# A change to a kernel

A Trainium2 kernel in Tile. Each change is traced through the code before it is run; then its result is given, and at the end why.

## The inputs

From the reference program:

~~~python
D_MODEL = 2048
BATCH = 1
SEQ = 256
DEPTH = 2
N_MIXERS = 2
N_SSD_LAYERS = (DEPTH + 1) // 2
N_DSA_LAYERS = DEPTH // 2
DN_ALPHA = (2.0 * DEPTH) ** 0.25
DN_BETA = (8.0 * DEPTH) ** -0.25
LN_EPS = 1e-5
RMS_EPS = 1e-6
SSD_EXPAND = 2
SSD_D_INNER = SSD_EXPAND * D_MODEL
SSD_HEAD_DIM = 64
SSD_N_HEADS = SSD_D_INNER // SSD_HEAD_DIM
SSD_N_GROUPS = 8
SSD_HEADS_PER_GROUP = SSD_N_HEADS // SSD_N_GROUPS
SSD_D_STATE = 128
SSD_D_CONV = 4
SSD_CHUNK = 256
SSD_CONV_DIM = SSD_D_INNER + 2 * SSD_N_GROUPS * SSD_D_STATE
SSD_IN_DIM = SSD_D_INNER + SSD_CONV_DIM + SSD_N_HEADS
SSD_NORM_GROUP = SSD_D_INNER // SSD_N_GROUPS
DSA_N_HEADS = 32
DSA_HEAD_DIM = 128
DSA_WIDTH = DSA_N_HEADS * DSA_HEAD_DIM
DSA_Q_RANK = 512
DSA_KV_RANK = 256
IDX_N_HEADS = 16
IDX_HEAD_DIM = 64
IDX_TOPK = 256
Q_BLOCK = 128
DSA_IN_DIM = DSA_Q_RANK + DSA_KV_RANK + IDX_HEAD_DIM + IDX_N_HEADS + DSA_WIDTH
kernel_name = 'hybrid_ssd_dsa_deepnorm'
~~~

The reference program's inputs, by name, type and shape:

~~~text
x: float32 [1, 256, 2048]
ssd_w_in: float32 [1, 2048, 10304]
ssd_conv_w: float32 [1, 4, 6144]
ssd_conv_b: float32 [1, 6144]
ssd_dt_bias: float32 [1, 64]
ssd_a_log: float32 [1, 64]
ssd_d_skip: float32 [1, 64]
ssd_norm_g: float32 [1, 4096]
ssd_w_out: float32 [1, 4096, 2048]
dsa_w_in: float32 [1, 2048, 4944]
dsa_q_norm_g: float32 [1, 512]
dsa_kv_norm_g: float32 [1, 256]
dsa_w_uq: float32 [1, 512, 4096]
dsa_w_uk: float32 [1, 32, 256, 128]
dsa_w_uv: float32 [1, 32, 256, 128]
dsa_w_idx_q: float32 [1, 512, 1024]
dsa_w_out: float32 [1, 4096, 2048]
ln_g: float32 [2, 2048]
ln_b: float32 [2, 2048]
~~~

## The kernel

This version passes the check below. Parts that the changes do not touch are left out, as marked.

~~~python
import math
from contextlib import ExitStack
import concourse.bass as bass
import concourse.tile as tile
from concourse import mybir
from concourse.masks import make_identity
from concourse._compat import with_exitstack
F32 = mybir.dt.float32
F32R = mybir.dt.float32r
I32 = mybir.dt.int32
AF = mybir.ActivationFunctionType
ALU = mybir.AluOpType
PSUM = bass.MemoryType.PSUM
P = 128
T = 256
D = 2048
KT = D // P
NG = 8
NH1 = 64
NH2 = 32
NIX = 16
ALPHA = 4.0 ** 0.25
LN_EPS = 1e-5
RMS_EPS = 1e-6
ATT_SCALE = 128.0 ** -0.5
BIG = 1.5e38
GONE = -3.4e38
MAGIC = 1597463007.0
# ... lines 29 to 32 left out
PC_CONV = 0
PC_NORM = 240
PC_SKIP = 272
PC_LNG = 304
PC_LNB = 320
PC_QG = 336
PC_KVG = 340
PC_N = 342
RAW = 4
SPLIT = 4
DT_AT = 2
ON_ACT = 1
EARLY = 8
HELD = 6
LAST = 8
AHEAD = 2
MOVING, FIRST8, OTHERS = range(3)
class Unit:
    def __init__(self, src, width, pe, use):
        self.src, self.width, self.pe, self.use = src, width, pe, use
class Stream:
    def __init__(self, nc, wraw, whi, wlo):
        self.nc, self.wraw, self.whi, self.wlo = nc, wraw, whi, wlo
        self.units, self.starts, self.active, self.behind = [], {}, [], []
        self.raws, self.parts, self.halfway = {}, {}, {}
        self.pos = self.ready = 0
        self.limit = 1 << 30
        self.homes = {}
    def add(self, src, width, pe, use):
        self.units.append(Unit(src, width, pe, use))
        return len(self.units) - 1
    def side(self, i, gen, behind=False):
        self.starts.setdefault(i, []).append((behind, gen))
    def load(self, i):
        if i < len(self.units):
            u = self.units[i]
            r = self.wraw.tile([P, 1024], F32, tag="raw", name=f"raw{i}")
            self.nc.sync.dma_start(r[:, :u.width], u.src)
            self.raws[i] = r
    def convert(self, i, eng, later=False):
        if i < len(self.units):
# ... lines 74 to 79 left out
            if len(l.shape) == 3:
                a, b = (t.rearrange("p (a b) -> p a b", a=4) for t in (a, b))
            else:
                l = l[:, :w]
            self.halfway[i] = (l, a, b)
        if not later:
            self.finish(i, eng)
    def places(self, i):
        if i in self.homes:
            pool, o = self.homes[i]
            return [pool.tile([P, 1088], F32R, tag=t, name=f"{t}{i}")[:, o:o + 1024]
                    for t in ("hi", "lo")]
        h = self.whi.tile([P, 1024], F32R, tag="hi", name=f"hi{i}")
        t = self.wlo.tile([P, 1088], F32R, tag="lo", name=f"lo{i}")
        use = self.units[i].use
        if use == FIRST8:
            return h, t.rearrange("p (a b) -> p a b", a=4)[:, :, 0:256]
        return h, t[:, 16:1040] if use == OTHERS else t[:, 0:1024]
    def finish(self, i, eng):
        if i in self.halfway:
            eng.tensor_sub(*self.halfway.pop(i))
        self.load(i + RAW)
    def start(self, i):
        assert i == self.ready
        self.convert(i, None, later=True)
        self.ready += 1
    def convert_to(self, end, eng=None):
        while self.ready < min(end, self.limit):
            self.convert(self.ready, eng or self.nc.vector)
            self.ready += 1
    def run(self, end):
        while self.pos < end:
            i = self.pos
            self.convert_to(i + SPLIT)
            self.units[i].pe(*self.parts.pop(i))
            for behind, (fn, *a) in self.starts.pop(i, []):
                (self.behind if behind else self.active).append(fn(*a))
            self.active = [g for g in self.active if next(g, self) is not self]
            self.behind = [g for g in self.behind if next(g, self) is not self]
            self.pos += 1
    def drain(self):
        for g in self.active + self.behind:
            for _ in g:
                pass
        self.active, self.behind = [], []
@with_exitstack
def trunk_kernel(ctx: ExitStack, tc: tile.TileContext, x, xt, w1, wdt, dtp, prm, wo1,
# ... lines 127 to 129 left out
    cpool = ctx.enter_context(tc.tile_pool(name="cpool", bufs=1))
    big = ctx.enter_context(tc.tile_pool(name="big", bufs=1))
    wraw = ctx.enter_context(tc.tile_pool(name="wraw", bufs=RAW))
    whi = ctx.enter_context(tc.tile_pool(name="whi", bufs=SPLIT))
    wlo = ctx.enter_context(tc.tile_pool(name="wlo", bufs=SPLIT))
    dram = ctx.enter_context(tc.tile_pool(name="dram", bufs=1, space=bass.MemoryType.DRAM))
    p_acc = ctx.enter_context(tc.tile_pool(name="p_acc", bufs=3, space=PSUM))
    p_y = ctx.enter_context(tc.tile_pool(name="p_y", bufs=2, space=PSUM))
    p_m = ctx.enter_context(tc.tile_pool(name="p_m", bufs=2, space=PSUM))
    p_s = ctx.enter_context(tc.tile_pool(name="p_s", bufs=1, space=PSUM))
    st = Stream(nc, wraw, whi, wlo)
    v = nc.vector
    def acc_tile(name):
        return p_acc.tile([P, 512], F32, tag="acc", name=name)
    def y_tile(name):
        return p_y.tile([P, 512], F32, tag="y", name=name)
    def m_tile(name):
        return p_m.tile([P, 512], F32, tag="m", name=name)
    def s_tile(name):
        return p_s.tile([P, 512], F32, tag="s", name=name)
    xT = big.tile([P, KT, 2 * T], F32R, tag="A", name="xT")
    scr = big.tile([P, 8192], F32, tag="C", name="scr")
    xr = scr[:, 0:4096].rearrange("p (k t) -> p k t", k=KT)
    w_dt = scr[:, 4096:5120].rearrange("p (k c) -> p k c", k=KT)
    par = cpool.tile([P, PC_N], F32, tag="par", name="par")
    convh = par[:, PC_CONV:PC_CONV + 240]
    dtb = cpool.tile([P, 2], F32, tag="dtb", name="dtb")
    ident = cpool.tile([P, P], F32, tag="ident", name="ident")
    make_identity(nc, ident)
    cmask = cpool.tile([P, 384], F32, tag="cmask", name="cmask")
# ... lines 160 to 163 left out
    sel = cpool.tile([P, 2, P], F32, tag="sel", name="sel")
# ... lines 165 to 167 left out
    yg = [big.tile([P, KT, 2 * T], F32R, tag="B", name="yg0"), None]
    def rsqrt(pool, dst, val, n, w, tag):
        t = pool.tile([n, w], F32, tag=tag, name=tag)
        v.tensor_scalar(dst.bitcast(I32), val.bitcast(I32), -0.5, MAGIC, op0=ALU.mult,
                        op1=ALU.add)
        for k in range(3):
            v.tensor_mul(t, dst, dst)
            v.scalar_tensor_tensor(t, t, -0.5, val, op0=ALU.mult, op1=ALU.mult)
            v.scalar_tensor_tensor(dst, t, 1.5, dst, op0=ALU.add, op1=ALU.mult)
    def rsqrt1_steps(dst, val, t):
        v.tensor_scalar(dst.bitcast(I32), val.bitcast(I32), -0.5, MAGIC1, op0=ALU.mult,
                        op1=ALU.add)
        for a in (A0, A1, A2):
            yield
            v.tensor_scalar(t, dst, dst, val, op0=ALU.mult, op1=ALU.mult)
            yield
            v.scalar_tensor_tensor(dst, t, -3.0 * a * a, dst, op0=ALU.add, op1=ALU.mult)
    def now(gen):
        for _ in gen:
            pass
    ssd = ExitStack()
    sp1 = ssd.enter_context(tc.tile_pool(name="sp1", bufs=1))
    sp2 = ssd.enter_context(tc.tile_pool(name="sp2", bufs=2))
    sp3 = ssd.enter_context(tc.tile_pool(name="sp3", bufs=3))
    acs_d = dram.tile([NH1, T], F32, tag="acs_d", name="acs_d")
    dtk = sp1.tile([P, 2, NH1], F32, tag="dtk", name="dtk")
    ask = sp1.tile([P, 2, NH1], F32, tag="ask", name="ask")
    p_dt = y_tile("p_dt")
    def small(k, n=P):
        return scr[:, 5120 + P * k:5120 + P * k + n]
    def dt_steps():
        x0, e, s, z, q, dtT = (small(k) for k in range(6))
        an = small(6, 1)
        da, acs = (scr[0:NH1, 6144 + T * k:6144 + T * (k + 1)] for k in range(2))
        nc.scalar.activation(x0, p_dt[:, 0:P], AF.Identity, bias=dtb[:, 0:1])
        nc.scalar.activation(an, dtb[:, 1:2], AF.Exp)
        v.scalar_tensor_tensor(e, x0, -1.0, x0, op0=ALU.mult, op1=ALU.min)
        v.tensor_scalar_mul(an, an, -1.0)
        nc.scalar.activation(e, e, AF.Exp)
        v.tensor_scalar_add(s, e, 2.0)
        v.reciprocal(z, s)
        yield
        v.tensor_mul(s, e, z)
        v.tensor_mul(z, s, s)
        v.tensor_scalar_mul(q, z, 1.0 / 17.0)
        yield
        for c in (15, 13, 11, 9, 7, 5, 3):
            v.scalar_tensor_tensor(q, q, 1.0 / c, z, op0=ALU.add, op1=ALU.mult)
            if c in (11, 5):
                yield
        yield
        v.scalar_tensor_tensor(q, q, 1.0, s, op0=ALU.add, op1=ALU.mult)
        v.tensor_scalar_max(x0, x0, 0.0)
        v.scalar_tensor_tensor(dtT, q, 2.0, x0, op0=ALU.mult, op1=ALU.add)
        for h in range(2):
            hs = slice(h * NH1, (h + 1) * NH1)
            v.tensor_scalar_mul(da[:, h * P:(h + 1) * P], dtT[hs, :], an[hs, :])
        v.tensor_tensor_scan(acs, da, da, 0.0, ALU.add, ALU.bypass)
        nc.gpsimd.dma_start(acs_d, acs)
        yield
        yield
        pt = m_tile("p_dtt")
        nc.tensor.transpose(pt[:, 0:P], dtT, ident)
        for h in range(2):
            o = P + h * NH1
            nc.tensor.transpose(pt[:, o:o + NH1], acs[:, h * P:(h + 1) * P],
                                ident[0:NH1, 0:NH1])
        yield
        v.tensor_copy(dtk.rearrange("p a b -> p (a b)"), pt[:, 0:128])
        v.tensor_copy(ask.rearrange("p a b -> p (a b)"), pt[:, 128:256])
        yield
        yg[1] = big.tile([P, KT, 2 * T], F32R, tag="C", name="yg1")
        yield
    def stream_w(half, cell, name, turn=True):
        def pe(h, l):
            if half == 0:
                cell["ps"] = acc_tile(name)
            ps, xs = cell["ps"], cell["x"][0]
            first, second = (1, 0) if half and turn else (0, 1)
            for lo in (first, second):
                for k in (0, 1, 6, 7, 4, 5, 2, 3) if lo and half == 0 else range(8):
                    kt, w = half * 8 + k, slice(k * P, (k + 1) * P)
                    last = half == 1 and lo == second and k == 7
                    if lo:
                        lw = l[:, w] if half else l[:, k // 2, k % 2 * P:(k % 2 + 1) * P]
                        nc.tensor.matmul(ps[:, 0:T], lw, xs[:, kt, 0:T], start=False,
                                         stop=last, skip_group_check=True)
                    else:
                        nc.tensor.matmul(ps, h[:, w], xs[:, kt, :], start=(kt == 0), stop=last,
                                         skip_group_check=True)
        return pe
    def halves(dst, ps, wait=True):
        nc.scalar.activation(dst, ps[:, T:2 * T], AF.Copy)
        if wait:
            yield
        v.tensor_add(dst, ps[:, 0:T], dst)
        yield
    G = [dict() for _ in range(NG)]
    MS = {}
    def conv_steps(g, kind, ci, cc, cell):
        ps = cell["ps"]
        acc = sp3.tile([P, T], F32, tag="cacc", name=f"ca{cc}")
        rw = sp3.tile([P, T], F32, tag="craw", name=f"cr{cc}")
        def w(k):
            return convh[:, cc * 5 + k:cc * 5 + k + 1]
        yield from halves(rw, ps)
        nc.scalar.activation(acc, rw, AF.Identity, scale=w(3), bias=w(4))
        yield
        for k in (2, 1, 0):
            d = 3 - k
            v.scalar_tensor_tensor(acc[:, d:], rw[:, :T - d], w(k), acc[:, d:],
                                   op0=ALU.mult, op1=ALU.add)
        yield
        nc.scalar.activation(rw, acc, AF.Tanh)
        yield
        if kind == "x":
            dst = sp2.tile([P, T], F32, tag="xs", name=f"xs{g}_{ci}", bufs=12)
        else:
            dst = sp1.tile([P, T], F32, tag=kind, name=f"{kind}{g}")
        v.scalar_tensor_tensor(dst, rw, 1.0, acc, op0=ALU.add, op1=ALU.mult)
        G[g][(kind, ci)] = dst
        yield
    def z_steps(g, ci, cell):
        ps = cell["ps"]
        zs = sp2.tile([P, T], F32, tag="zs", name=f"zs{g}_{ci}", bufs=4)
        yield from halves(zs, ps, wait=g * 4 + ci < NG * 4 - 2)
        th = sp3.tile([P, T], F32, tag="craw", name=f"zt{g}_{ci}")
        nc.scalar.activation(th, zs, AF.Tanh, scale=0.5)
        yield
        v.scalar_tensor_tensor(zs, th, 1.0, zs, op0=ALU.add, op1=ALU.mult)
        G[g][("z", ci)] = zs
        yield
    def cb_steps(g):
        pm = m_tile(f"cb{g}")
        b, c = G[g][("B", 0)], G[g][("C", 0)]
        nc.tensor.matmul(pm[:, 0:256], b[:, 0:P], c, start=True, stop=True)
        nc.tensor.matmul(pm[:, 256:384], b[:, P:T], c[:, P:T], start=True, stop=True)
        yield
        cm = sp2.tile([P, 384], F32, tag="cbm", name=f"cbm{g}")
        v.tensor_mul(cm, pm[:, 0:384], cmask)
        G[g]["cbm"] = cm
        yield
    def abc_steps(g, c):
        h = g * 8 + 2 * c
        a = sp3.tile([P, 2, T], F32, tag="abc", name=f"abc{h}")
        nc.gpsimd.dma_start(a, acs_d[h:h + 2, :].rearrange("(o h) t -> o h t", o=1)
                            .broadcast_to([P, 2, T]))
        G[g][("abc", c)] = a
        yield
    def m_steps(g, c):
        a = G[g].pop(("abc", c))
        es = []
        for k in range(2):
            hh = g * 8 + 2 * c + k
            e = sp3.tile([P, 384], F32, tag="E", name=f"E{hh}")
            for s, o in ((0, 0), (1, 256)):
                src, dst = a[:, k, s * P:T], e[:, o:o + T - s * P]
                if k < ON_ACT:
                    nc.scalar.activation(dst, src, AF.Relu, scale=-1.0, bias=ask[:, s, hh:hh + 1])
                else:
                    v.tensor_scalar(dst, src, ask[:, s, hh:hh + 1], 0.0,
                                    op0=ALU.subtract, op1=ALU.min)
            es.append(e)
        yield
        for k, e in enumerate(es):
            nc.scalar.activation(e, e, AF.Exp, scale=-1.0 if k < ON_ACT else 1.0)
        yield
        ms = []
        for k, e in enumerate(es):
            hh = g * 8 + 2 * c + k
            m = sp2.tile([P, 384], F32, tag="M", name=f"M{hh}", bufs=4)
            v.tensor_mul(m, e, G[g]["cbm"])
            ms.append(m)
        G[g][("M", c)] = ms
        yield
    def xst_steps(g, half):
        xsT = sp2.tile([P, 2, 2, P], F32, tag="xsT", name=f"xsT{g}_{half}")
        pm = m_tile(f"pxs{g}_{half}")
        for c in (0, 1):
            for s in (0, 1):
                o = (2 * s + c) * P
                nc.tensor.transpose(pm[:, o:o + P],
                                    G[g][("x", 2 * half + c)][:, s * P:(s + 1) * P], ident)
        yield
        h0 = g * 8 + 4 * half
        v.tensor_mul(xsT.rearrange("p s c (k q) -> p s (c k) q", k=2),
                     pm.rearrange("p (s h q) -> p s h q", s=2, h=4),
                     dtk[:, :, h0:h0 + 4].unsqueeze(3).broadcast_to([P, 2, 4, 64]))
        G[g][("xsT", half)] = xsT
        yield
    def y_steps(g, half):
        py = y_tile(f"y{g}_{half}")
        xsT = G[g][("xsT", half)]
        ms = [G[g].pop(("M", 2 * half + c)) for c in (0, 1)]
        for c in (0, 1):
            for s in (0, 1):
                ws = slice(s * 256, 256 + s * 128)
                for k in (0, 1):
                    ks = slice(64 * k, 64 * k + 64)
                    nc.tensor.matmul(py[ks, c * T + s * P:(c + 1) * T], xsT[:, s, c, ks],
                                     ms[c][k][:, ws], start=(c == 0 and s == 0),
                                     stop=(s == 1), skip_group_check=True)
        yield
        vts = [G[g][("x", 2 * half + c)] for c in (0, 1)]
        for c, vt in enumerate(vts):
            j = PC_SKIP + g * 4 + 2 * half + c
            v.scalar_tensor_tensor(vt, vt, par[:, j:j + 1], py[:, c * T:(c + 1) * T],
                                   op0=ALU.mult, op1=ALU.add)
            v.tensor_mul(vt, vt, G[g].pop(("z", 2 * half + c)))
        yield
        sqs = [sp2.tile([P, T], F32, tag="sq", name=f"sq{g}_{2 * half + c}", bufs=3)
               for c in (0, 1)]
        for vt, sq in zip(vts, sqs):
            nc.scalar.activation(sq, vt, AF.Square)
        yield
        if half == 0:
            nc.gpsimd.tensor_add(sqs[1], sqs[1], sqs[0])
            G[g]["sq"] = sqs[1]
            return
        for sq in sqs:
            nc.gpsimd.tensor_add(sq, sq, G[g].pop("sq"))
            G[g]["sq"] = sq
        yield
        yield
        yield
        b, k = divmod(g, 2)
        if k == 0:
            MS[b] = s_tile(f"ms{b}")
        nc.tensor.matmul(MS[b][:, 0:T], sel[:, k, :], sq, start=(k == 0), stop=(k == 1))
        yield
    def norm_steps(b):
        ms = sp1.tile([2, T], F32, tag="ms", name=f"msv{b}")
        nc.scalar.activation(ms, MS[b][0:2, 0:T], AF.Copy)
        md, rd = (dram.tile([2, T], F32, tag=t, name=f"{t}{b}") for t in ("ms_d", "rs_d"))
        nc.gpsimd.dma_start(md, ms)
        col = sp1.tile([P, 4], F32, tag="col", name=f"col{b}")
        rcl = sp1.tile([P, 4], F32, tag="rcl", name=f"rcl{b}")
        nc.gpsimd.dma_start(col, md.rearrange("g (q j) -> (g q) j", j=4))
        yield
        yield
        yield
        v.tensor_scalar_add(col, col, 4.0 * RMS_EPS)
        rsqrt(sp1, rcl, col, P, 4, "rq")
        nc.gpsimd.dma_start(rd.rearrange("g (q j) -> (g q) j", j=4), rcl)
        rb = sp1.tile([P, 2, T], F32, tag="rb", name=f"rbs{b}")
        nc.gpsimd.dma_start(rb, rd.rearrange("(o g) t -> o g t", o=1).broadcast_to([P, 2, T]))
        yield
        yield
        yield
        fts = {}
        for c in range(10):
            if c > 1:
                cc = 8 * b + c - 2
                dst = yg[cc // 16][:, cc % 16, :]
                v.tensor_sub(dst[:, T:2 * T], fts.pop(c - 2), dst[:, 0:T].bitcast(F32))
            if 0 < c < 9:
                cc = 8 * b + c - 1
                nc.scalar.activation(yg[cc // 16][:, cc % 16, 0:T], fts[c - 1], AF.Copy)
            if c < 8:
                g, cc = 2 * b + c // 4, 8 * b + c
                ft = fts[c] = sp3.tile([P, T], F32, tag="yf", name=f"yf{cc}")
                v.scalar_tensor_tensor(ft, G[g].pop(("x", c % 4)),
                                       par[:, PC_NORM + cc:PC_NORM + cc + 1],
                                       rb[:, c // 4, :], op0=ALU.mult, op1=ALU.mult)
            yield
            if b < 3:
                yield
    xcell = [xT]
    for g in range(NG):
        for kind, n in (("B", 1), ("C", 1), ("x", 4), ("z", 4)):
            for ci in range(n):
                cell = {"x": xcell}
                for half in range(2):
                    k = len(st.units)
                    i = st.add(w1[k], 1024, stream_w(half, cell, f"acc{k}", turn=k > 1),
                               OTHERS if half else FIRST8)
                if kind == "z":
                    st.side(i, (z_steps, g, ci, cell))
                else:
                    cc = {"x": g * 4 + ci, "B": 32 + g, "C": 40 + g}[kind]
                    st.side(i, (conv_steps, g, kind, ci, cc, cell))
    n_ssd = len(st.units)
    def out_proj(arr, act, name, evac, lead, tail, hold):
        cells = [{} for _ in range(4)]
        def mm(n, kb, h, l, half, part=None, cols=(0, 512), first=0):
            c0, c1 = cols
            ps = cells[n]["ps"][half][:, c0:c1] if part is None else part
            for k in range(2):
                kk = kb * 2 + k
                a = act[kk // 16][:, kk % 16, :]
                ah = a[:, half * P:(half + 1) * P]
                al = a[:, T + half * P:T + (half + 1) * P]
                hs, ls = h[:, k * 512 + c0:k * 512 + c1], l[:, k * 512 + c0:k * 512 + c1]
                nc.tensor.matmul(ps, ah, hs, start=(kk == 2 * first), stop=False)
                nc.tensor.matmul(ps, ah, ls, start=False, stop=False)
                nc.tensor.matmul(ps, al, hs, start=False, stop=(kk == 31))
        held = []
        def unit(n, kb):
            def pe(h, l):
                if kb == 0:
                    mk = (acc_tile, y_tile)[n % 2]
                    cells[n]["ps"] = [mk(f"{name}{n}_{j}") for j in range(2)]
                mm(n, kb, h, l, 0)
                if n == 3 and kb >= 16 - hold:
                    held.append((n, kb, h, l))
                    if kb == 15:
                        tail(cells[n], held, mm)
                else:
                    mm(n, kb, h, l, 1)
            i = st.add(arr[n * 16 + kb], 1024, pe, MOVING)
            if kb == 15 and n < 3:
                for half in range(2):
                    st.side(i, (evac, n, half, cells[n]))
        for n in (0, 1):
            for kb in range(lead):
                unit(n, kb)
        for n in (0, 1):
            for kb in range(lead, 16):
                unit(n, kb)
        for n in (2, 3):
            for kb in range(16):
                unit(n, kb)
    L = {}
    def residual(n, half, cell):
        cs = slice(n * 512, (n + 1) * 512)
        rr = L["r"][:, half, cs]
        v.scalar_tensor_tensor(rr, L["x"][:, half, cs], ALPHA, cell["ps"][half],
                               op0=ALU.mult, op1=ALU.add)
        for k in range(2):
            v.bn_stats(L["st"][:, half, 2 * n + k, :], rr[:, k * T:(k + 1) * T])
        yield
    out_proj(wo1, yg, "o1_", residual, 12, lambda *a: L["tail1"](*a), HELD)
    n_o1 = len(st.units)
    st.limit = n_o1 + AHEAD
    st.side(DT_AT, (dt_steps,))
    for g in range(NG):
        u = 20 * g
        gap = 5 if g < 7 else 2
        st.side(u + 9, (cb_steps, g))
        st.side(u + 13, (xst_steps, g, 0))
        st.side(u + 18 + (g == NG - 1), (xst_steps, g, 1))
        for c in range(4):
            st.side(max(u + 5 + gap * c, 9 + c), (abc_steps, g, c))
            st.side(u + 13 + gap * c, (m_steps, g, c))
            if c % 2:
                st.side(u + 18 + max(gap * c, 2 * c), (y_steps, g, c // 2))
        if g % 2:
            st.side(u + 18 + gap * 3 + 7, (norm_steps, g // 2), behind=g < NG - 1)
    def load_x(a, b):
        nc.sync.dma_start(xr[:, a:b, :], xt[:, a:b, :])
    def split_x(a, b):
        nc.scalar.activation(xT[:, a:b, 0:T], xr[:, a:b, :], AF.Copy)
        v.tensor_sub(xT[:, a:b, T:2 * T], xr[:, a:b, :], xT[:, a:b, 0:T].bitcast(F32))
    zero = scr[:, 7168:7425]
    v.memset(zero, 0.0)
    nc.scalar.activation(zero[:, 256:257], zero[:, 256:257], AF.Copy)
    for _ in range(14):
        nc.tensor.matmul(p_dt[:, 256:512], zero[:, 0:P], zero[:, 0:256], start=True, stop=True)
    load_x(0, 4)
    load_x(4, 8)
    st.load(0)
    nc.sync.dma_start(w_dt, wdt)
    load_x(8, 12)
    load_x(12, 16)
    nc.sync.dma_start(par, prm)
    for h in (0, NH1):
        nc.sync.dma_start(dtb[h:h + NH1, :], dtp)
    for i in range(1, RAW):
        st.load(i)
    split_x(0, 4)
    split_x(4, 8)
    st.convert_to(1)
    split_x(8, 12)
    split_x(12, 16)
    st.run(1)
    for kt in range(KT):
        for h in range(2):
            nc.tensor.matmul(p_dt[h * NH1:(h + 1) * NH1, 0:P], w_dt[:, kt, :],
                             xr[:, kt, h * P:(h + 1) * P], start=(kt == 0),
                             stop=(kt == KT - 1), skip_group_check=True)
    v.tensor_scalar_mul(convh, convh, 0.5)
    st.run(n_ssd + 27)
    ssd.close()
    d1 = ctx.enter_context(tc.tile_pool(name="d1", bufs=1))
    between = ExitStack()
    wmore = between.enter_context(tc.tile_pool(name="wmore", bufs=6))
    for i in (-2, -1, 0, 1, 2, 3, 8, 9):
        st.homes[n_o1 + i] = wmore, 56
    rx = big.tile([P, 4, D], F32, tag="A", name="rx")
    L["r"], L["x"] = rx[:, 0:2, :], rx[:, 2:4, :]
    x1f = [rx[:, 2 + k, 0:512].rearrange("p (j t) -> p j t", j=4) for k in range(2)]
    L["st"] = d1.tile([P, 2, 8, 6], F32, tag="st", name="st1")
    for n in range(2):
        cs = slice(n * 1024, (n + 1) * 1024)
        nc.gpsimd.dma_start(L["x"][:, :, cs], x[:, cs].rearrange("(h p) c -> p h c", p=P))
    x1_d = dram.tile([P, 2, D], F32, tag="x1_d", name="x1_d")
    def ln_stats(half):
        mv, rs, ve, t = (d1.tile([P, k], F32, tag=f"{t}{half}", name=f"{t}{half}")
                         for t, k in (("mv", 2), ("rs", 1), ("ve", 1), ("t", 1)))
        v.bn_aggr(mv, L["st"][:, half].rearrange("p a b -> p (a b)"))
        v.tensor_scalar_add(ve, mv[:, 1:2], LN_EPS)
        return mv, rs, rsqrt1_steps(rs, ve, t)
    X1 = []
    def stream_tok(kb, width, cell, name, held=None):
        def mm(kb, h, l, half):
            ps = cell["ps"][half][:, 0:width]
            for k in range(2):
                kt = kb * 2 + k
                ah = X1[0][:, kt, half * P:(half + 1) * P]
                al = X1[0][:, kt, T + half * P:T + (half + 1) * P]
                hs, ls = h[:, k * width:(k + 1) * width], l[:, k * width:(k + 1) * width]
                nc.tensor.matmul(ps, ah, hs, start=(kt == 0), stop=False)
                nc.tensor.matmul(ps, ah, ls, start=False, stop=False)
                nc.tensor.matmul(ps, al, hs, start=False, stop=(kt == 15))
        def pe(h, l):
            if kb == 0:
                cell["ps"] = [acc_tile(f"{name}{j}") for j in range(2)]
            mm(kb, h, l, 0)
            if held is None:
                mm(kb, h, l, 1)
                return
            held.append((kb, h, l))
            L["early"](kb)
            if len(held) == EARLY:
                for a in held:
                    mm(*a, 1)
                st.limit = 1 << 30
                st.convert_to(n_o1 + EARLY + 4)
        return pe
    GT = {}
    def gate_steps(h, cell):
        ps, d2 = cell["ps"], L["d2"]
        if h < 16:
            g = A["gates"][h]
        else:
            g = d2.tile([P, T], F32, tag="gate", name=f"gate{h}", bufs=7)
        yield from halves(g, ps)
        th = d2.tile([P, T], F32, tag="og", name=f"gth{h}", bufs=3)
        nc.scalar.activation(th, g, AF.Tanh, scale=0.5)
        yield
        v.scalar_tensor_tensor(g, th, 1.0, g, op0=ALU.add, op1=ALU.mult)
        GT[h] = g
        yield
    def add_gate(h):
        cell = {"x": xcell}
        for half in range(2):
            i = st.add(wg[h * 2 + half], 1024, stream_w(half, cell, f"g{h}"),
                       OTHERS if half else FIRST8)
        st.side(i, (gate_steps, h, cell))
    A = {}
    def lat_norm(cell, width, g0, nt, name, dst):
        bs = d1.tile([P, 2, 6], F32, tag=name + "b", name=name + "b")
        mv = d1.tile([P, 2, 2], F32, tag=name + "m", name=name + "m")
        ss = d1.tile([P, 2], F32, tag=name + "s", name=name + "s")
        rs = d1.tile([P, 2], F32, tag=name + "r", name=name + "r")
        ps, tok = cell["ps"], A[name]
        for half in range(2):
            nc.scalar.activation(tok[:, half, :], ps[half][:, 0:tok.shape[2]], AF.Copy)
            v.bn_stats(bs[:, half], ps[half][:, 0:width])
        yield
        for half in range(2):
            v.bn_aggr(mv[:, half, :], bs[:, half])
        v.tensor_mul(ss, mv[:, :, 0], mv[:, :, 0])
        v.scalar_tensor_tensor(ss, ss, RMS_EPS, mv[:, :, 1], op0=ALU.add, op1=ALU.add)
        rsqrt(d1, rs, ss, P, 2, "sq")
        for half in range(2):
            v.tensor_scalar_mul(tok[:, half, 0:width], tok[:, half, 0:width], rs[:, half:half + 1])
        yield
        yield
        for q in range(nt // 2):
            pm = m_tile(f"{name}t{q}")
            for k in range(2):
                for half in range(2):
                    o = k * T + half * P
                    c = (2 * q + k) * P
                    nc.tensor.transpose(pm[:, o:o + P], tok[:, half, c:c + P], ident)
            yield
            for k in range(2):
                kt = 2 * q + k
                gs = par[:, g0 + kt:g0 + kt + 1]
                hi, lo = A[dst][:, kt, 0:T], A[dst][:, kt, T:2 * T]
                nc.scalar.activation(hi, pm[:, k * T:(k + 1) * T], AF.Copy, scale=gs)
                v.scalar_tensor_tensor(lo, pm[:, k * T:(k + 1) * T], gs, hi.bitcast(F32),
                                       op0=ALU.mult, op1=ALU.subtract)
            yield
    def kidx_steps(cell):
        yield
        tok, kd = A["kv"], A["kd"]
        v.tensor_scalar_mul(A["wi"], tok[:, :, 320:336], 0.25 * 0.125)
        for k in range(2):
            v.tensor_copy(kd[:, :, k * 64:(k + 1) * 64], tok[:, :, 256:320])
        yield
        yield
        pm = m_tile("kdt")
        for half in range(2):
            nc.tensor.transpose(pm[:, half * P:(half + 1) * P], kd[:, half, :], ident)
        yield
        v.tensor_copy(A["kp"], pm[:, 0:T])
        yield
    cells = {"kv": {}, "q": {}}
    held = []
    for kb in range(8):
        i = st.add(wcq[kb], 1024, stream_tok(kb, 512, cells["q"], "qp",
                                             held if kb < EARLY else None), MOVING)
    st.side(i, (lat_norm, cells["q"], 512, PC_QG, 4, "q", "cqT"))
    for kb in range(8):
        i = st.add(wkv[kb], 672, stream_tok(kb, 336, cells["kv"], "kvp"), MOVING)
    st.side(i, (lat_norm, cells["kv"], 256, PC_KVG, 2, "kv", "ckvT"))
    st.side(i, (kidx_steps, cells["kv"]))
    gates = iter(range(NH2))
    for _ in range(3):
        add_gate(next(gates))
    def idx_pe(q, cell):
        def pe(h, l):
            cell["ps"] = acc_tile(f"ix{q}")
            for k in range(2):
                ps = cell["ps"][:, k * T:(k + 1) * T]
                for kt in range(4):
                    o = (k * 4 + kt) * P
                    nc.tensor.matmul(ps, h[:, o:o + P], cqT[:, kt, 0:T], start=(kt == 0), stop=False)
                    nc.tensor.matmul(ps, h[:, o:o + P], cqT[:, kt, T:2 * T], start=False, stop=False)
                    nc.tensor.matmul(ps, l[:, o:o + P], cqT[:, kt, 0:T], start=False, stop=(kt == 3))
        return pe
    def idx_steps(q, cell):
        qx = A["qx"][:, q]
        nc.scalar.activation(qx.rearrange("p a b -> p (a b)"), cell["ps"], AF.Copy)
        yield
        yield
        kp = A["kp"]
        wi = A["wi"]
        sc = A["sc"]
        for k in range(2):
            c = 2 * q + k
            pj = y_tile(f"sa{c}"), m_tile(f"sb{c}")
            for a, w, b, n in ((P, T, 0, T), (0, P, T, P)):
                for j in range(2):
                    js = slice(64 * j, 64 * j + 64)
                    nc.tensor.matmul(pj[j][:, b:b + n], qx[js, k, a:w], kp[js, 0:n],
                                     start=True, stop=True, skip_group_check=True)
            yield
            for j in range(2):
                r = A["ra"][:, k, j * 384:(j + 1) * 384]
                nc.scalar.activation(r, pj[j][:, 0:384], AF.Relu)
            for j in range(2):
                r = A["ra"][:, k, j * 384:(j + 1) * 384]
                hd = 2 * c + j
                for a, b, n, h in ((128, 0, 256, 1), (0, 256, 128, 0)):
                    v.scalar_tensor_tensor(sc[:, a:a + n], r[:, b:b + n], wi[:, h, hd:hd + 1],
                                           sc[:, a:a + n], op0=ALU.mult, op1=ALU.add)
        yield
    def top_steps():
        sc = A["sc"]
        for k in range(8):
            for j, (a, b) in enumerate(((0, 128), (128, 384))):
                m8 = d2.tile([P, 8], F32, tag=f"m8{j}", name=f"m8_{k}_{j}")
                v.max(m8, sc[:, a:b])
                v.match_replace(sc[:, a:b], m8, sc[:, a:b], GONE)
            yield
        v.tensor_scalar(mb, sc, -3.2e38, -BIG, op0=ALU.is_gt, op1=ALU.mult)
        v.tensor_add(mb, mb, A["cb"])
        yield
    for q in range(4):
        cell = {}
        i = st.add(wix[q], 1024, idx_pe(q, cell), MOVING)
        st.side(i, (idx_steps, q, cell))
    st.side(i + 5, (top_steps,))
    for _ in range(5):
        add_gate(next(gates))
    PR = {}
# ... lines 737 to 757 left out
    def pair_b(p):
        def pe(h, l):
            pq = s_tile(f"q{p}")
            for k in range(2):
                ps = pq[:, k * T:(k + 1) * T]
                for kt in range(4):
                    o = (k * 4 + kt) * P
                    nc.tensor.matmul(ps, h[:, o:o + P], cqT[:, kt, 0:T], start=(kt == 0), stop=False)
                    nc.tensor.matmul(ps, h[:, o:o + P], cqT[:, kt, T:2 * T], start=False, stop=False)
                    nc.tensor.matmul(ps, l[:, o:o + P], cqT[:, kt, 0:T], start=False, stop=(kt == 3))
            PR[p]["pq"] = pq
        return pe
    def evac_steps(p, names):
        for nm in names:
            ps = PR[p]["p" + nm]
            if nm == "v":
                hi, lo = (d2.tile([P, T], F32R, tag=f"hv{k}", name=f"hv{p}_{k}", bufs=3)
                          for k in range(2))
                t = d2.tile([P, T], F32, tag="hv2", name=f"hv{p}_2", bufs=3)
# ... lines 777 to 781 left out
            pp = ps.rearrange("p (k t) -> p k t", k=2)
            w = T if nm == "k" else P
            hi, lo = (d2.tile([P, 2, w], F32R, tag=f"h{nm}{k}", name=f"h{nm}{p}_{k}") for k in range(2))
            t = d2.tile([P, 2, P], F32, tag=f"h{nm}2", name=f"h{nm}{p}_2")
# ... lines 786 to 790 left out
    def head_steps(h):
# ... lines 792 to 800 left out
        lg = d2.tile([P, 384], F32, tag="lg", name=f"lgs{h}")
        mx = d2.tile([P, 2], F32, tag="mx", name=f"mx{h}")
        sm = d2.tile([P, 2], F32, tag="sm", name=f"sm{h}")
        rn = d2.tile([P, 2], F32, tag="rn", name=f"rn{h}")
# ... lines 805 to 824 left out
        ph, pl = (d2.tile([P, T], F32R, tag=f"prT{j}", name=f"prT{h}_{j}") for j in range(2))
        p2 = d2.tile([P, P], F32, tag="prT2", name=f"prT{h}_2")
# ... lines 827 to 837 left out
        og = d2.tile([P, T], F32, tag="og", name=f"og{h}", bufs=3)
        v.tensor_mul(og, po[:, 0:T], GT.pop(h))
        if h == 0:
            OG.append(big.tile([P, KT, 2 * T], F32R, tag="A", name="og0"))
        if h == 16:
            OG.append(big.tile([P, KT, 2 * T], F32R, tag="C", name="og1"))
# ... lines 844 to 849 left out
    OG = []
    left = NH2 - 8
    for p in range(NH2 // 2):
        src = wab[2 * p]
        i = st.add(wab[2 * p], 1024, pair_a(p), MOVING)
        st.side(i, (evac_steps, p, ("k", "v")))
        i = st.add(wab[2 * p + 1], 1024, pair_b(p), MOVING)
        st.side(i, (evac_steps, p, ("q",)))
        st.side(i + 3, (head_steps, 2 * p))
        st.side(i + 5, (head_steps, 2 * p + 1))
        n = (left * (p + 1)) // 16 - (left * p) // 16
        for _ in range(n):
            add_gate(next(gates))
    n_heads = len(st.units)
    def residual2(n, half, cell):
        cs = slice(n * 512, (n + 1) * 512)
        rr = L["r"][:, half, cs]
        v.scalar_tensor_tensor(rr, rr, ALPHA, cell["ps"][half], op0=ALU.mult, op1=ALU.add)
        for k in range(2):
            v.bn_stats(L["st"][:, half, 2 * n + k, :], rr[:, k * T:(k + 1) * T])
        yield
    out_proj(wo2, OG, "o2_", residual2, 13, lambda *a: L["tail2"](*a), LAST)
    pts = {}
    def normed(half, between=()):
# ... lines 874 to 880 left out
        nm = d1.tile([P, 1], F32, tag=f"nm{half}", name=f"nm{half}")
        for n in range(4):
# ... lines 883 to 885 left out
            if n % 2:
                nc.scalar.activation(s, s, AF.Identity, scale=rs, bias=nm)
            else:
                v.tensor_scalar(s, s, mv[:, 0:1], rs, op0=ALU.subtract, op1=ALU.mult)
    def turn(half, q):
        pts[half, q] = pm = (m_tile, m_tile, s_tile, y_tile)[q](f"x1t{half}{q}")
        for j in range(4):
            kt = 4 * q + j
            nc.tensor.transpose(pm[:, j * P:(j + 1) * P], L["r"][:, half, kt * P:(kt + 1) * P],
                                ident)
    def put(half, q):
# ... lines 897 to 903 left out
        if q < 2:
            v.tensor_copy(hi, t)
        else:
            nc.scalar.activation(hi, t, AF.Copy)
        yield
        v.tensor_sub(lo, t, hi.bitcast(F32))
    def tail1(cell, held, mm):
# ... lines 911 to 914 left out
        X1.append(big.tile([P, KT, 2 * T], F32R, tag="B", name="x1T"))
# ... lines 916 to 924 left out
        st.limit = n_o1 + EARLY
# ... lines 926 to 933 left out
        def split():
            st.start(n_o1 + 6)
            st.start(n_o1 + 7)
            yield
            st.finish(n_o1 + 6, v)
# ... lines 939 to 956 left out
    sC = big.tile([P, 8192], F32, tag="C", name="sC")
    o = [0]
    def area(*shape):
        n = math.prod(shape)
        t = sC[:, o[0]:o[0] + n]
        o[0] += n
        if len(shape) == 2:
            t = t.rearrange("p (a b) -> p a b", a=shape[0])
        elif len(shape) == 3:
            t = t.rearrange("p (a b c) -> p a b c", a=shape[0], b=shape[1])
        return t
# ... lines 968 to 983 left out
    lat = ctx.enter_context(tc.tile_pool(name="lat", bufs=1))
    cqT = lat.tile([P, 4, 2 * T], F32R, tag="cqT", name="cqT")
    lat.tile([P, 8], F32, tag="gap", name="gap")
    ckvT = lat.tile([P, 2, 2 * T], F32R, tag="ckvT", name="ckvT")
    A.update(ckvT=ckvT, cqT=cqT)
    mb = lat.tile([P, 384], F32, tag="mb", name="mb")
    heads = ExitStack()
    d2 = L["d2"] = heads.enter_context(tc.tile_pool(name="d2", bufs=2))
    def x1_steps():
        for n in range(4):
            cs = slice(n * 512, (n + 1) * 512)
            gb = [d2.tile([P, 512], F32, tag=t, name=f"gb{n}_{t}") for t in ("hk0", "hk1")]
            for k in range(2):
                nc.gpsimd.dma_start(gb[k], lnr[k:k + 1, cs].broadcast_to([P, 512]))
            yield
            for op, w in ((v.tensor_mul, gb[0]), (v.tensor_add, gb[1])):
                for half in range(2):
                    r = L["r"][:, half, cs]
                    yield
                    op(r, r, w)
    def last(cell, held, mm):
        r, sts = L["r"], L["st"]
        def mean(half):
            mv, rs, ve, t = (d1.tile([P, k], F32, tag=f"{a}{half}", name=f"{a}{half}")
                             for a, k in (("mv", 2), ("rs", 1), ("ve", 1), ("t", 1)))
            v.bn_aggr(mv, sts[:, half].rearrange("p a b -> p (a b)"))
            v.tensor_scalar_add(ve, mv[:, 1:2], LN_EPS)
            return mv, rs, rsqrt1_steps(rs, ve, t)
        def cut(half, n):
            cs = slice(n * 512, (n + 1) * 512)
            return r[:, half, cs], gbf[:, 0, cs], gbf[:, 1, cs]
        def center(half, n, mv):
            s, g, _ = cut(half, n)
            v.scalar_tensor_tensor(s, s, mv[:, 0:1], g, op0=ALU.subtract, op1=ALU.mult)
        def scale(half, n, rs):
            s, _, b = cut(half, n)
            v.scalar_tensor_tensor(s, s, rs, b, op0=ALU.mult, op1=ALU.add)
            cs = slice(n * 512, (n + 1) * 512)
            nc.sync.dma_start(out[half * P:(half + 1) * P, cs], s)
        def normed2(half):
            mv, rs, steps = mean(half)
            for n in range(4):
                next(steps, None)
                next(steps, None)
                center(half, n, mv)
            now(steps)
            for n in range(4):
                scale(half, n, rs)
        def scaled(n):
            s, g, _ = cut(1, n)
            v.tensor_mul(s, s, g)
            sums[n] = acc_tile(f"c{n}")
# ... lines 1036 to 1073 left out
    fin = big.tile([P, 4, D], F32, tag="B", name="fin")
    L["r"], gbf = fin[:, 0:2, :], fin[:, 2:4, :]
    nc.gpsimd.dma_start(fin[:, 0:2, :], x1_d)
    st.side(n_heads + 7, (x1_steps,))
    nc.gpsimd.dma_start(gbf, lnr[2:4, :].rearrange("(o h) t -> o h t", o=1).broadcast_to([P, 2, D]))
    st.run(n_heads + 40)
    heads.close()
    wmore = ctx.enter_context(tc.tile_pool(name="wlast", bufs=4))
    for i in range(len(st.units) - 4, len(st.units)):
        st.homes[i] = wmore, 48
    st.run(len(st.units))
    st.drain()
def _arrays(i):
    import numpy as np
    def blocks(w, cols):
        k, n = w.shape
        w = w.reshape(k // 256, 2, P, n // cols, cols).transpose(3, 0, 2, 1, 4)
        return w.reshape(-1, P, 2 * cols)
    def columns(w):
        n = w.shape[1]
        return w.reshape(2, 8, P, n // P, P).transpose(3, 0, 2, 1, 4).reshape(-1, P, 1024)
    def chan(a):
        a = a.reshape((-1, P) + a.shape[1:])
        return np.swapaxes(a, 0, 1).reshape(P, -1)
# ... lines 1098 to 1100 left out
    order = []
    for g in range(NG):
        order += [bc[:, g * P:(g + 1) * P], bc[:, 1024 + g * P:1024 + (g + 1) * P],
                  xs[:, g * 512:(g + 1) * 512], z[:, g * 512:(g + 1) * 512]]
# ... lines 1105 to 1110 left out
    def pairs(w, nk):
        return w.reshape(nk, P, 16, 256).transpose(2, 1, 0, 3)
# ... lines 1113 to 1132 left out
def kernel(**inputs):
# ... lines 1134 to 1140 left out
    for name, a in _arrays({k: _np.asarray(a) for k, a in inputs.items()}).items():
        a = _np.ascontiguousarray(a)
        arrays[f"in_{name}_dram"] = a
        args.append(nc.dram_tensor(f"in_{name}_dram", a.shape, _mybir.dt.from_np(a.dtype), kind="ExternalInput").ap())
    args.append(nc.dram_tensor("out_0_dram", (T, D), _mybir.dt.float32, kind="ExternalOutput").ap())
# ... lines 1146 to 1150 left out
~~~

## The check

Each version is built for the chip and then run in the instruction-level simulator with its race detector on. The run must end, and the outputs must be finite and agree with the reference within bounds. A version can fail by a data race, a semaphore race, a deadlock, NaN or inf, wrong values, a read of memory that it has not written, or a refusal by the build. The simulator fills memory that was never written with NaN and refuses most reads of bytes that still belong to an earlier tile. Tile gives a tile its slot at its first write; tiles of one tag take their slots in the order in which the code first writes them, while other ready work may be reordered; a deadlock over slots is found when the kernel is built.

## Change 1, to the kernel above

~~~diff
--- before.py
+++ after.py
@@ -387,9 +387,8 @@
         for sq in sqs:
             nc.gpsimd.tensor_add(sq, sq, G[g].pop("sq"))
             G[g]["sq"] = sq
-        yield
-        yield
-        yield
+        for _ in range(3 if g == NG - 1 else 6):
+            yield
         b, k = divmod(g, 2)
         if k == 0:
             MS[b] = s_tile(f"ms{b}")
@@ -431,7 +430,8 @@
                                        rb[:, c // 4, :], op0=ALU.mult, op1=ALU.mult)
             yield
             if b < 3:
-                yield
+                for _ in range(5 if c == 3 and b < 2 else 1):
+                    yield
     xcell = [xT]
     for g in range(NG):
         for kind, n in (("B", 1), ("C", 1), ("x", 4), ("z", 4)):
@@ -501,18 +501,18 @@
     st.limit = n_o1 + AHEAD
     st.side(DT_AT, (dt_steps,))
     for g in range(NG):
-        u = 20 * g
-        gap = 5 if g < 7 else 2
-        st.side(u + 9, (cb_steps, g))
+        u, final = 20 * g, g == NG - 1
+        made = (13, 15, 17, 19) if final else (14, 18, 23, 28)
+        st.side(u + 13, (cb_steps, g))
         st.side(u + 13, (xst_steps, g, 0))
-        st.side(u + 18 + (g == NG - 1), (xst_steps, g, 1))
+        st.side(u + (20 if final else 22), (xst_steps, g, 1))
         for c in range(4):
-            st.side(max(u + 5 + gap * c, 9 + c), (abc_steps, g, c))
-            st.side(u + 13 + gap * c, (m_steps, g, c))
-            if c % 2:
-                st.side(u + 18 + max(gap * c, 2 * c), (y_steps, g, c // 2))
+            st.side(max(u + (5 + 2 * c if final else made[c] - 8), 9 + c), (abc_steps, g, c))
+            st.side(u + made[c], (m_steps, g, c))
+        st.side(u + (20 if final else 22), (y_steps, g, 0))
+        st.side(u + (24 if final else 33), (y_steps, g, 1))
         if g % 2:
-            st.side(u + 18 + gap * 3 + 7, (norm_steps, g // 2), behind=g < NG - 1)
+            st.side(u + (31 if final else 43), (norm_steps, g // 2), behind=not final)
     def load_x(a, b):
         nc.sync.dma_start(xr[:, a:b, :], xt[:, a:b, :])
     def split_x(a, b):
~~~

### Trace

1. The diff, in order.
 - `y_steps`: 3 yields before the `MS[b]` matmul become 6, except for g=7. Touches tag `sq` (3 slots) and the `s` bank.
 - `norm_steps`: after c==3, for b<2, the inner wait grows from 1 to 5. Touches `xs` (12 slots), `yf`, `rb` and `yg`.
 - Side table: `cb_steps` goes to u+13, `xst_steps` half 1 to u+22 (final u+20), and m to u+14/18/23/28 (final 13/15/17/19). `abc_steps` starts 8 units earlier than m (final u+5+2c). y goes to u+22 and u+33 (final 20, 24), norm to u+43 (final 31). Touches `abc`, `E`, `M`, `cbm`, `xsT`, `zs`, and tags `m` and `y`.
 No shape, pool or operand changes, so no space sum or operand rule is at stake.

2. Clock rule. `run(i)` issues the unit's pe, appends the new generators, then advances each one once. A generator started at i does step k at i+k-1. Units of a group are B 0-1, C 2-3, x 4-11, z 12-19. `conv_steps` sets its `G` entry at step 6: B at u+6, C at u+8, and x at u+10, 12, 14, 16. `z_steps` writes `zs` at u+13, 15, 17, 19 and sets `G` three units later (z3 at u+22), except z2 and z3 of the final group, two units later.

3. Are all dictionary entries present? cb at u+13 finds B and C, and sets `cbm` at u+14. The first M product is at u+16 (final u+15), so `cbm` exists. xst half 0 at u+13 has x0 and x1 (u+10, u+12), while half 1 at u+22 has x3 (u+16). y half 0 at u+22 pops M0 (u+16) and M1 (u+20), and its step 2 at u+23 pops z1 (u+18). y half 1 at u+33 needs M3, set at 28+2=30. Final group: M1 at 157 and y at 160; M3 at 161, xsT at 161, y half 1 at 164. Each key is set first.

4. First trip against `dt_steps`, started at 2. Its `nc.gpsimd.dma_start(acs_d, acs)` falls at 7 and the `dtk`/`ask` copies at 10. abc for g=0 starts at max(6,9)=9, then 10, 15, 20. xst is at 13 and m at 14. All follow their producers in code, and Tile supplies the waits across the DRAM tile.

5. B and C have one slot each. Could a later cb lose them? B of g+1 is first written at u+26 and C at u+28; cb reads at u+13. `cbm` has two slots: last read at u+30, reused by g+2 at u+54.

6. `abc`, 3 slots. Writes are at u+6, 10, 15, 20 and reads at u+14, 18, 23, 28. Tile 3 (u+20) needs tile 0 (u+14); the next group's tile 0 (u+26) needs tile 1 (u+18); its tile 2 (u+35) needs tile 3 (u+28). Group 7 writes at 145, 147, 149, 151. The first three need reads at 138, 143, 148. The write at 151 needs the read of abc(7,0) at 153, which is later in the code.
 Is that a cycle? The read at 153 needs the DMA of 145 and two `E` slots, freed by the M products at 150. Those products need M slots freed by y(6,0) at 142. None of it needs Pool work traced after 151. Even a strictly ordered Pool queue therefore gets past it.

7. `M`, 4 slots, two per m. M2 at u+25 needs y half 0 at u+22; the next group's M0 at u+36 needs y half 1 at u+33. Group 7's M0 at 155 and M1 at 157 need y(6,1) at 153. M2 at 159 needs y(7,0) at 160, again a forward wait.
 Followed through: y(7,0) on PE needs M0, M1, xsT(7,0) (154) and a `y` bank evacuated at 154. Ahead of it on PE stand unit 160 and xst(7,1), now moved to 160. Unit 160 was converted by position 157 through `self.convert_to(i + SPLIT)`. Its two `acc` banks are free because z1 was evacuated by 156 and z2 at 157. The transposes need x3 (156) and an `m` bank read at 154. Nothing there needs a Vector instruction behind M2, so the moved xst does not close a loop.

8. `xsT`, 2 slots: written at u+14 and u+23, read at u+22 and u+33. The next writes at u+34 and u+43 follow those reads. Group 7 writes at 154 and 161 after reads at 142 and 153. `zs`, 4 slots: z0 and z1 are last read at u+23 and rewritten at u+33, 35; z2 and z3 at u+34 and rewritten at u+37, 39. The margin is three units.

9. `sq`, 3 slots. Half 0 squares at u+24 and adds at u+25; half 1 squares at u+35 and adds at u+36. The later matmul keeps one tile until u+42. The next squares at u+44 take two slots, so they fit. Near the end, sq(7,0) and sq(7,1) at 162 find two slots free since 156, while sq(6,3) is read by the matmul of 162. The squares at 166 need the slots freed by that matmul and by the add of 163.

10. Does norm see a finished `MS[b]`? For odd g the matmul is at step 10 of y half 1: 33+9=u+42, and norm copies at u+43. Final: 164+6=170 against 171. The `s` bank has one slot: the even matmul at U+42 (U=40b), odd at U+62, read at U+63, next `MS` at U+82. For b=3 the start matmul at 162 follows the read at 143, and its stop is at 170.

11. The riskiest tag is `xs`, 12 slots for 8 tiles per norm. norm starts at U+63 and c=0 is its seventh step, U+69. Reads of x(2b,c) come at U+69, 71, 73, 75. With the added wait, x(2b+1,c) is read at U+81, 83, 85, 87.
 Group 2b+3 writes x at U+70, 72, 74, 76: each one unit after the read that frees its slot. Group 2b+4 writes from U+90, after 81. For b=2, start 143 gives reads at 149, 151, 153, 155 against writes of group 7 at 150, 152, 154, 156. No forward wait arises.

12. `rb` has one slot: last read U+87, rewritten at U+106; b=2 reads until 163 and b=3 rewrites at 174. `yf` holds at most three tiles, since `fts.pop(c - 2)` precedes the new one.

13. Does `out_proj` read `yg` before it is written? The lo half of cc=8b+j is written at c=j+2. For b=1 the end is 131. For b=2 it runs from 153 to 167 in steps of two. Unit n=0, kb reads kk=2kb and 2kb+1 at 160+kb; kb=8 is at 168, after 167. For b=3, norm at 171 writes cc 24 to 31 at 179 to 186; kb=12 is at 184 and kb=15 at 187. `st.run(n_ssd + 27)` ends after 186, so the final write is issued before `ssd.close()`.

14. The `y` banks: out_proj takes two at unit 172, and the last y evacuation is at 165. The `m` banks hold cb and xst at u+13 and are read at u+14.

15. Weighing. Every new start follows its producers, and the only forward slot waits, abc(7,3) and M(7,2), resolve without a cycle. The riskiest new access is the write of x(2b+3) one unit after its slot is freed; it is closed by `G[g].pop(("x", c % 4))` at U+69 to U+75. The omitted lines (such as `convert` and `tail1`) are not changed and are not judged. The forecast is a pass.

Verdict before the run: it passes the check (chance of passing: 90 in 100).

### Result

The version passed the check.

## Why change 1 passed

A near version read memory that it had not written, or went out of bounds:

~~~text
RuntimeError: Attempt to read data for sbuf tensor yg1_557 (id: 80) accessed memory that's potentially conflicting with
  - scr_87 (line 151, id: 7)
~~~

From that version to this one:

~~~diff
--- before.py
+++ after.py
@@ -431,5 +431,5 @@
             yield
             if b < 3:
-                for _ in range(5 if c == 3 else 1):
+                for _ in range(5 if c == 3 and b < 2 else 1):
                     yield
     xcell = [xT]
~~~

The tight place is the hand-over of `yg` to `out_proj`. For b=2, `norm_steps` starts at 143, reaches c=0 at 149 and writes the last lo half (cc=23, at c=9) at 167. The matmuls of n=0, kb=11 read cc 22 and 23 at unit 171, so four units remain.

The near version differs only in `for _ in range(5 if c == 3 else 1):`. There b=2 also takes four extra yields. c=4 moves from 157 to 161 and c=9 from 167 to 171. `run` calls `self.units[i].pe(*self.parts.pop(i))` before it advances the generators. The matmul reading `al = a[:, T + half * P:T + (half + 1) * P]` for kk=23 is therefore traced before the `v.tensor_sub` that fills it.

Those bytes belong to `yg[1]`, which has the tag "C" slot of `scr`. The message names exactly this pair: a read of `yg1_557` conflicting with `scr_87`. It prints no column, so cc=23 is likely by the count.

The rule comes from the code's trace order and the stated check: a read traced before the write gets no wait on it, and the simulator refuses most reads of bytes that still belong to an earlier tile. `c == 3 and b < 2` keeps the long pause away from b=2.

On a chip. No chip run of this version is shown, and a pass in the simulator leaves that open.

The trace in hindsight. Step 13 decided it: b=2 writes "from 153 to 167", ahead of kb 8 to 11 at 168 to 171. It did not test the same pause at b=2, which would end at 171.

Step 7 is false in "a `y` bank evacuated at 154": with two slots, y(7,0) follows y(6,0), whose bank is evacuated at 143. Its conclusion stands. Step 6 is false in a detail, "two `E` slots, freed by the M products at 150": with three slots, E56 follows E53, whose product is at 145, and only E57 follows E54, whose product is at 150. Both come before 153, so its conclusion stands too.

Step 15 is doubtful in "The riskiest new access is the write of x(2b+3)"; the near run broke at `yg1`. The pass settles at the build the forward waits of abc(7,3) and M(7,2). No verdict rested on a left-out line.

To carry over. When yields are added to a generator that fills a buffer for later units, recount its last write for every loop value against the first unit that reads it, remembering that a unit's matmuls are traced before that unit's generator steps.
